# A change to a kernel

A Trainium2 kernel in Tile. Each change is traced through the code before it is run; then its result is given, and at the end why.

## The inputs

From the reference program:

~~~python
D_MODEL = 1024
BATCH = 1
SEQ = 512
DEPTH = 2
SB_HEADS = 4
SB_DIM = 64
DIFF_HEADS = 4
DIFF_QK_DIM = 64
DIFF_V_DIM = 2 * DIFF_QK_DIM
MLA_HEADS = 4
MLA_NOPE = 64
MLA_ROPE = 32
MLA_V = 64
MLA_Q_RANK = 256
MLA_KV_RANK = 128
MIX_WIDTH = SB_HEADS * SB_DIM + DIFF_HEADS * DIFF_V_DIM + MLA_HEADS * MLA_V
W_IN_SPLITS = (
    SB_HEADS * SB_DIM,
    SB_HEADS * SB_DIM,
    SB_HEADS * SB_DIM,
    DIFF_HEADS * 2 * DIFF_QK_DIM,
    DIFF_HEADS * 2 * DIFF_QK_DIM,
    DIFF_HEADS * DIFF_V_DIM,
    MLA_Q_RANK,
    MLA_KV_RANK,
    MLA_ROPE,
)
W_IN_COLS = sum(W_IN_SPLITS)
D_FF = 2816
PLE_DIM = 256
ROPE_THETA = 500000.0
PARTIAL_ROT = DIFF_QK_DIM // 4
Q_BLOCK = 128
EPS = 1e-6
kernel_name = 'hybrid_sb_diff_mla_macaron_trunk'
_drawn_inputs = setup_inputs
def setup_inputs(seed: int = 0) -> dict:
    key = jax.random.key(seed)
    ks = jax.random.split(key, 32)
    f32 = jnp.float32
    def w(k, shape, fan_in):
        return jax.random.normal(k, shape, f32) * (fan_in ** -0.5)
    def gain(k, shape):
        return 1.0 + 0.02 * jax.random.normal(k, shape, f32)
    L, D = DEPTH, D_MODEL
    return {
        'x': jax.random.normal(ks[0], (BATCH, SEQ, D), f32),
        'p': jax.random.normal(ks[1], (DEPTH, BATCH, SEQ, PLE_DIM), f32),
        'positions': jnp.broadcast_to(jnp.arange(SEQ, dtype=jnp.int32), (BATCH, SEQ)),
        'norm_ffn1': gain(ks[2], (L, D)),
        'w_ffn1_gu': w(ks[3], (L, D, 2 * D_FF), D),
        'w_ffn1_down': w(ks[4], (L, D_FF, D), D_FF),
        'norm_mix': gain(ks[5], (L, D)),
        'w_in': w(ks[6], (L, D, W_IN_COLS), D),
        'mla_q_norm': gain(ks[7], (L, MLA_Q_RANK)),
        'mla_w_uq': w(ks[8], (L, MLA_Q_RANK, MLA_HEADS * (MLA_NOPE + MLA_ROPE)), MLA_Q_RANK),
        'mla_kv_norm': gain(ks[9], (L, MLA_KV_RANK)),
        'mla_w_ukv': w(ks[10], (L, MLA_KV_RANK, MLA_HEADS * (MLA_NOPE + MLA_V)), MLA_KV_RANK),
        'diff_lambda_q1': 0.1 * jax.random.normal(ks[11], (L, DIFF_QK_DIM), f32),
        'diff_lambda_k1': 0.1 * jax.random.normal(ks[12], (L, DIFF_QK_DIM), f32),
        'diff_lambda_q2': 0.1 * jax.random.normal(ks[13], (L, DIFF_QK_DIM), f32),
        'diff_lambda_k2': 0.1 * jax.random.normal(ks[14], (L, DIFF_QK_DIM), f32),
        'diff_subln': gain(ks[15], (L, DIFF_V_DIM)),
        'w_out': w(ks[16], (L, MIX_WIDTH, D), MIX_WIDTH),
        'norm_ffn2': gain(ks[17], (L, D)),
        'w_ffn2_gu': w(ks[18], (L, D, 2 * D_FF), D),
        'w_ffn2_down': w(ks[19], (L, D_FF, D), D_FF),
        'norm_ple': gain(ks[20], (L, D)),
        'w_ple_gate': w(ks[21], (L, D, D), D),
        'w_ple_proj': w(ks[22], (L, PLE_DIM, D), PLE_DIM),
        'norm_final': gain(ks[23], (D,)),
    }
def setup_inputs(seed=0):
    import zlib
    import numpy as np
    out = dict(_drawn_inputs(seed))
    spreads = {}
    factors = {'norm_ffn1': 4.646,
     'mla_q_norm': 8.0,
     'mla_kv_norm': 8.0,
     'diff_subln': 15.041,
     'norm_ffn2': 6.753,
     'norm_ple': 64.0,
     'norm_final': 8.46}
    for name, (base, spread) in spreads.items():
        noise = np.random.default_rng([zlib.crc32(name.encode()), seed]).standard_normal(out[name].shape)
        drawn = base * np.exp(spread * noise) if base else spread * noise
        out[name] = __import__('jax').numpy.asarray(drawn.astype(out[name].dtype))
    for name, factor in factors.items():
        out[name] = (out[name] * factor).astype(out[name].dtype)
    return out
~~~

## The kernel

This version passes the check below. Parts that the changes do not touch are left out, as marked.

~~~python
import math
import numpy as np
import concourse.bass as bass
import concourse.bacc as bacc
import concourse.tile as tile
from concourse import mybir
from concourse.bass_utils import run_bass_kernel_spmd
F32 = mybir.dt.float32
F32R = mybir.dt.float32r
I32 = mybir.dt.int32
AF = mybir.ActivationFunctionType
ALU = mybir.AluOpType
AX = mybir.AxisListType
PSUM = bass.MemoryType.PSUM
P = 128
S = 512
D = 1024
KD = D // P
FF = 2816
NJ = FF // P
HALVES = ((0, 11), (11, 22))
DEPTH = 2
EPS = 1e-6
HALF_ROWS = (slice(0, S // 2), slice(S // 2, S))
NEG = -1.0e30
INV_D = [float.fromhex(v) for v in (
    '0x1.0000000000000p+0', '0x1.8d27600000000p-3', '0x1.3411900000000p-5', '0x1.ddee9e0000000p-8',
    '0x1.72ba420000000p-10', '0x1.1f91f00000000p-12', '0x1.be21880000000p-15', '0x1.5a0f4e0000000p-17')]
INV_M = [float.fromhex(v) for v in (
# ... lines 30 to 33 left out
ORDER = ('sb', 'df', 'sv', 'lat', 'dv', 'heads', 'o0', 'o2', 'pp', 'o6')
KINDS = ('sb', 'df', 'ml')
def _chunk_plan():
    plan = []
    def ffn(n):
        for lo, hi in HALVES:
            for j in range(lo, hi):
                plan.append((('g', n, j), KD * P))
                plan.append((('v', n, j), KD * P))
            for m in range(KD):
                plan.append((('dn', n, lo, m, 0), 6 * P))
                plan.append((('dn', n, lo, m, 1), 5 * P))
    ffn(1)
    def out(k0, k1):
        step = 8 // (k1 - k0)
        return [(('out', k0, k1, m, m + step), 1024) for m in range(0, KD, step)]
# ... lines 50 to 65 left out
PLAN = _chunk_plan()
WCOLS = sum(c for _, c in PLAN)
def _layer_weights(z, l):
    def kt(w):
        return w.reshape(-1, P, w.shape[1]).transpose(1, 0, 2)
# ... lines 71 to 82 left out
    sv = np.concatenate([win[:, :, 512:768], win[:, :, 2688:2720]], axis=2)
    parts = []
    for key, cols in PLAN:
        t = key[0]
# ... lines 87 to 108 left out
        else:
            w = pg[:, :, key[1] * P:(key[1] + 1) * P]
        parts.append(np.ascontiguousarray(w).reshape(-1))
        assert parts[-1].size == P * cols, key
    return np.concatenate(parts)
GAINS = (('norm_ffn1', 8), ('norm_mix', 8), ('norm_ffn2', 8), ('norm_ple', 8),
         ('mla_q_norm', 2), ('mla_kv_norm', 1), ('diff_subln', 1))
GCOL = {}
# ... lines 117 to 122 left out
NG = _c + 8
# ... lines 124 to 150 left out
def _pieces(v, n):
    out = []
    for i in range(n):
        if i == n - 1:
            out.append(float(np.float32(v)))
        else:
            e = math.floor(math.log2(abs(v))) - 11
            p = math.floor(v / 2.0 ** e) * 2.0 ** e
            out.append(p)
            v -= p
    return out
class Clock:
    def __init__(self):
        self.now = {'PE': 0.0, 'DVE': 0.0, 'ACT': 0.0, 'DMA': 0.0}
        self.written, self.used, self.free = {}, {}, {}
    @staticmethod
    def name(ap):
        return ap.tensor.name
    def ready(self, ap, engine=None):
        t, by = self.written.get(self.name(ap), (0.0, engine))
        return t + (0.0 if by == engine else 0.2 if by == 'PE' else 0.13)
    def start(self, engine, outs, ins):
        return max([self.now[engine]] + [self.ready(a, engine) for a in ins]
                   + [self.free.get(self.name(a), 0.0) for a in outs])
    def run(self, engine, cost, outs, ins, after=0.0):
        end = self.start(engine, outs, ins) + cost
        self.now[engine] = end
        for a in outs:
            self.written[self.name(a)] = (max(end + after, self.written.get(self.name(a), (0.0,))[0]), engine)
        for a in outs + ins:
            self.used[self.name(a)] = max(end + after, self.used.get(self.name(a), 0.0))
class Meter:
    def __init__(self, eng, clock, name):
        self.eng, self.clock, self.name = eng, clock, name
    def __getattr__(self, method):
        f = getattr(self.eng, method)
        def call(*args, **kw):
            r = f(*args, **kw)
            aps = [(k, v) for k, v in list(enumerate(args)) + list(kw.items()) if hasattr(v, 'tensor')]
            outs = [v for k, v in aps if k in (0, 'out', 'accum_out')]
            ins = [v for k, v in aps if k not in (0, 'out', 'accum_out')]
            self.clock.run(self.name, self.cost(method, outs, ins, args), outs, ins)
            return r
        return call
    def cost(self, method, outs, ins, args):
        n = 1
        for d in outs[0].shape[1:]:
            n *= d
        if self.name == 'PE':
            if method == 'transpose':
                return 0.84e-3 * n
            return 0.42e-3 * n * (4 if ins[-1].dtype == F32 else 1)
        if self.name == 'ACT':
            return 0.06 + 0.84e-3 * n + (0.09 if len(ins) > 1 else 0.0)
        fast = method in ('tensor_scalar', 'tensor_copy') and ins[0].space != PSUM
        return 0.07 + (0.53e-3 if fast else 1.04e-3) * n
class Engines:
    def __init__(self, nc):
        self.clock = Clock()
        self.vector = Meter(nc.vector, self.clock, 'DVE')
        self.scalar = Meter(nc.scalar, self.clock, 'ACT')
        self.tensor = Meter(nc.tensor, self.clock, 'PE')
        self.gpsimd, self.sync = nc.gpsimd, nc.sync
class Norm:
    def __init__(self, body, name, l, operands=True):
        self.b, self.name, self.l, self.operands = body, name, l, operands
        self.x, self.ss, self.last = [], None, None
    def take(self, k):
        if self.operands:
            self.operand(k)
        self.square(k)
    def operand(self, k):
        b = self.b
        if k % 4 == 0:
            self.xh, self.xl = b.quad(name='xh'), b.quad(name='xl')
        xh, xl = self.xh[:, k % 4], self.xl[:, k % 4]
        b.split(xh, xl, b.res[k], b.gain(self.name, self.l, k))
        self.x.append((xh, xl))
    def square(self, k, cols=slice(None)):
        b = self.b
        if self.operands or k < KD - 1:
            sq = b.t2(name='sq')[:, cols]
            b.nc.scalar.activation(sq, b.res[k][:, cols], AF.Square)
        if k == 0:
            self.ss = sq
        elif not self.operands and k == KD - 1:
            self.last = b.t2(name='sql') if self.last is None else self.last
            b.nc.scalar.activation(self.last[:, cols], b.res[k][:, cols], AF.Square)
        else:
            ss = self.ss[:, cols]
            b.nc.vector.tensor_tensor(out=ss, in0=ss, in1=sq, op=ALU.add)
    def rstd(self):
        if self.ss is None:
            for k in range(KD):
                self.square(k)
        return self.b.rsqrt(self.b.colsum([self.ss]), D)
SETS = {AF.Silu: 'silu_and_others', AF.Sin: 'silu_and_others', AF.Sigmoid: 'sigmoid_and_others',
        AF.Exp: 'natural_log_exp_and_others', AF.Ln: 'natural_log_exp_and_others'}
BIAS = 0.5
WARM = 14
WINDOW = 4
BANKS = {'bank': 4, 'bank2': 4}
class Body:
    def __init__(self, tc, ctx, a, out, depth=DEPTH):
        self.tc, self.nc, self.a, self.out, self.depth = tc, Engines(tc.nc), a, out, depth
        self.bare = tc.nc
        pool = lambda name, bufs, **kw: ctx.enter_context(tc.tile_pool(name=name, bufs=bufs, **kw))
        self.const = pool('const', 1)
        self.wp = pool('wp', 2)
        self.quads = pool('quads', 10)
        self.temps = pool('temps', 18)
        self.pairs = pool('pairs', 5)
        self.dram = pool('dram', 1, space=bass.MemoryType.DRAM)
        self.stage = pool('stage', 8)
        self.act_set, self.act_load, self.act_users = None, None, []
        self.small = pool('small', 24)
        self.ps = pool('ps', BANKS['bank'], space=PSUM)
        self.ps2 = pool('ps2', BANKS['bank2'], space=PSUM)
        self.any_bank = 0
        self.slots = {kind: [None] * n for kind, n in BANKS.items()}
        self.held = {kind: set() for kind in BANKS}
        self.chunks = [(l, key, cols) for l in range(depth) for key, cols in PLAN]
        self.offs, o = [], 0
        for l in range(depth):
            o = 0
            for _, cols in PLAN:
                self.offs.append(o)
                o += P * cols
        self.fetched, self.loaded, self.next_fetch, self.next_load, self.next_use = {}, {}, 0, 0, 0
    def t2(self, shape=(P, S), dt=F32, name='t2'):
        return self.temps.tile(list(shape), dt, name=name, tag='t2')
    def quad(self, shape=(P, 4, S), dt=F32R, name='q8'):
        return self.quads.tile(list(shape), dt, name=name, tag='q8')
    def sm(self, w=1, name='sm'):
        return self.small.tile([P, w], F32, name=name, tag='sm')
    def act(self, out, in_, func, **kw):
        order = mybir.DependencyInfo(mybir.DependencyClass.NoSync, mybir.DependencyReason.DATA)
        if self.act_set != SETS[func]:
            self.act_set = SETS[func]
            self.act_load = self.bare.scalar.preload_act_table_set(self.act_set)
            self.nc.clock.now['ACT'] += 1.28
            for u in self.act_users:
                self.tc.add_manual_dep(self.act_load.ins, u.ins.name, order, reason='tables')
            self.act_users = []
        i = self.nc.scalar.activation(out, in_, func, **kw)
        self.tc.add_manual_dep(i.ins, self.act_load.ins.name, order, reason='tables')
        self.act_users = self.act_users[-23:] + [i]
    def slot(self, kind):
        used = self.nc.clock.used
        return min((used.get(n, 0.0), i) for i, n in enumerate(self.slots[kind]) if n not in self.held[kind])
    def bank(self, name='bank', kind='bank', hold=False):
        ps = (self.ps if kind == 'bank' else self.ps2).tile([P, S], F32, name=name, tag=kind)
        t, i = self.slot(kind)
        self.slots[kind][i] = ps.tensor.name
        self.nc.clock.free[ps.tensor.name] = t + 0.13
        if hold:
            self.held[kind].add(ps.tensor.name)
        return ps
    def bank2(self, name='bank', hold=False):
        return self.bank(name, 'bank2', hold)
    def done(self, ps):
        for held in self.held.values():
            held.discard(ps.tensor.name)
    @staticmethod
    def at_once(steps):
        while True:
            try:
                next(steps)
            except StopIteration as e:
                return e.value
    def room(self, kind):
        while len(self.held[kind]) >= BANKS[kind]:
            yield 'blocked'
        yield from self.after(self.slot(kind)[0] + 0.13)
    def when(self, *aps):
        yield from self.after(max(self.nc.clock.ready(a) for a in aps))
    def after(self, t):
        if self.nc.clock.now['PE'] < t:
            yield t
    def either(self, name='bank'):
        self.any_bank = (self.any_bank + 1) % 8
        return self.bank(name) if (self.any_bank + 1) * BANKS['bank'] // 8 > self.any_bank * BANKS['bank'] // 8 \
            else self.bank2(name)
    def lighter(self, out, in_):
        c = self.nc.clock
        t = {e: c.start(e, [out], [in_]) + m.cost('tensor_copy', [out], [in_], ())
             for e, m in (('ACT', self.nc.scalar), ('DVE', self.nc.vector))}
        t['DVE'] += BIAS
        return min(t, key=t.get)
    def copy(self, out, in_, scale=None):
        nc = self.nc
        if self.lighter(out, in_) == 'ACT':
            if scale is None:
                nc.scalar.copy(out=out, in_=in_)
            else:
                nc.scalar.activation(out, in_, AF.Copy, scale=scale)
        elif scale is None:
            nc.vector.tensor_copy(out, in_)
        else:
            nc.vector.tensor_scalar(out, in_, scale, None, op0=ALU.mult)
    def st2(self, dt=F32, name='st'):
        return self.stage.tile([P, S], dt, name=name, tag='st')
    def move(self, out, in_, queue=None):
        as_f32 = lambda a: a.bitcast(F32) if a.dtype == F32R else a
        (queue or self.nc.sync).dma_start(out=as_f32(out), in_=as_f32(in_))
        self.nc.clock.run('DMA', 0.5, [out], [in_], 4.6)
    def fetch(self, i, half=None):
        l, key, cols = self.chunks[i]
        if i not in self.fetched:
            self.fetched[i] = self.wp.tile([P, cols], F32, name='raw', tag='raw')
        raw, o = self.fetched[i], self.offs[i]
        c = slice(0, cols) if half is None else slice(half * cols // 2, (half + 1) * cols // 2)
        src = self.a['wts'][l, o:o + P * cols].rearrange('(p c) -> p c', p=P)
        self.nc.sync.dma_start(out=raw[:, c], in_=src[:, c])
    def split_to(self, i):
        while self.next_load <= i:
            n = self.next_load
            while self.next_fetch <= min(n + 1, len(self.chunks) - 1):
                self.fetch(self.next_fetch)
                self.next_fetch += 1
            hi = self.wp.tile([P, self.chunks[n][2]], F32R, name='whi', tag='whi')
            lo = self.wp.tile([P, self.chunks[n][2]], F32R, name='wlo', tag='wlo')
            raw = self.fetched.pop(n)
            half = self.chunks[n][2] // 2
            for c in (slice(0, half), slice(half, None)) if n == 0 else (slice(None),):
                self.split(hi[:, c], lo[:, c], raw[:, c])
            self.loaded[n] = (hi, lo)
            self.next_load += 1
    def weights(self, l, key, ahead=2):
        i = self.next_use
        last = len(self.chunks) - 1
        assert self.chunks[i][:2] == (l, key), (self.chunks[i], l, key)
        self.split_to(min(i + ahead, last))
        self.next_use += 1
        return self.loaded.pop(i)
    def mm3(self, ps, wh, wl, xh, xl, start, stop):
        mm = self.nc.tensor.matmul
        mm(ps, wh, xh, start=start, stop=False)
        mm(ps, wh, xl, start=False, stop=False)
        mm(ps, wl, xh, start=False, stop=stop)
    def split(self, hi, lo, src, scale=None):
        nc = self.nc
        self.copy(hi, src, scale)
        if scale is None:
            nc.vector.tensor_tensor(out=lo, in0=src, in1=hi.bitcast(F32), op=ALU.subtract)
        else:
            nc.vector.scalar_tensor_tensor(lo, src, scale, hi.bitcast(F32), op0=ALU.mult, op1=ALU.subtract)
    def colsum(self, tiles, kind='bank'):
        ps = self.bank('sum', kind, hold=True)
        for i, t in enumerate(tiles):
            self.nc.tensor.matmul(ps, self.ones, t, start=i == 0, stop=i == len(tiles) - 1)
        return ps
    def rsqrt_steps(self, ps, n, y=None, t=None):
        nc = self.nc
        y = self.t2(name='ry') if y is None else y
        t = self.t2(name='rt') if t is None else t
        self.act(y, ps, AF.Ln, scale=1.0 / n, bias=self.eps)
        self.act(y, y, AF.Exp, scale=-0.5)
        nc.scalar.activation(t, y, AF.Square)
        yield from self.when(t)
        nc.vector.scalar_tensor_tensor(t, ps, n * EPS, t, op0=ALU.add, op1=ALU.mult)
        nc.vector.tensor_scalar(t, t, -0.5 / n, 1.5, op0=ALU.mult, op1=ALU.add)
        nc.vector.tensor_tensor(out=t, in0=y, in1=t, op=ALU.mult)
        self.done(ps)
        return t
    def rsqrt(self, ps, n):
        return self.at_once(self.rsqrt_steps(ps, n))
    def gain(self, name, l, k):
        c = GCOL[name, l] + k
        return self.gains[:, c:c + 1]
    def setup(self):
        nc, a = self.nc, self.a
        self.gains = self.const.tile([P, NG], F32, name='gains')
        nc.gpsimd.dma_start(out=self.gains, in_=a['gains'])
        self.ones = self.const.tile([P, P], F32, name='ones')
        nc.vector.memset(self.ones, 1.0)
        warm = self.bank('warm')
        for _ in range(WARM):
            nc.tensor.matmul(warm[:, 0:P], self.ones, self.ones, start=True, stop=True)
        self.next_fetch = 1
        self.res = [self.const.tile([P, S], F32, name=f'res{k}') for k in range(KD)]
        for k in range(KD):
            if k in (0, 2):
                self.fetch(0, k // 2)
            nc.sync.dma_start(out=self.res[k], in_=a['xT'][k * P:(k + 1) * P, :])
            if k == 6:
                self.fetch(1)
                self.next_fetch = 2
        cst = self.cst = self.const.tile([P, 8 + P + P + S + 4 * P], F32, name='cst')
        self.cc = cst[:, 0:8]
        self.ident = cst[:, 8:8 + P]
        self.m_strict = cst[:, 8 + P:8 + 2 * P]
        self.m_incl = cst[:, 8 + 2 * P:8 + 2 * P + S]
        self.spread = cst[:, 8 + 2 * P + S:].rearrange('p (h m) -> p h m', h=4)
        self.eps = self.const.tile([P, 1], F32, name='eps')
        nc.vector.memset(self.eps, EPS)
    def setup_late(self):
        nc, a = self.nc, self.a
        nc.sync.dma_start(out=self.cst, in_=a['cst'])
        posi = self.t2(dt=I32, name='posi')
        nc.gpsimd.dma_start(out=posi, in_=a['pos'].broadcast_to([P, S]))
        pos = self.t2(name='pos')
        nc.vector.tensor_copy(pos, posi)
        tabs = []
        for c in (0, 4):
            s, co = self.sincos(pos, self.cc[:, c:c + 1])
            st = self.const.tile([P, S], F32, name=f'sin{c}')
            nc.vector.tensor_scalar(st, s, self.cc[:, c + 1:c + 2], None, op0=ALU.mult)
            ct = self.const.tile([P, S], F32, name=f'cos{c}')
            nc.vector.tensor_copy(ct, co)
            tabs.append((ct, st))
        self.rope_d, self.rope_m = tabs
        lam = self.const.tile([P, self.depth], F32, name='lam')
        lv = self.t2((P, DEPTH * 4 * 64), name='lv')
        nc.gpsimd.dma_start(out=lv, in_=a['lam'].broadcast_to([P, DEPTH * 4 * 64]))
        lv = lv.rearrange('p (l f d) -> p l f d', l=DEPTH, f=4)
        pr = self.t2((P, DEPTH, 2, 64), name='lpr')
        for i in range(2):
            nc.vector.tensor_tensor(out=pr[:, :, i], in0=lv[:, :, 2 * i], in1=lv[:, :, 2 * i + 1], op=ALU.mult)
        dot = self.sm(DEPTH * 2, name='ldot')
        nc.vector.tensor_reduce(out=dot, in_=pr.rearrange('p l f d -> p (l f) d'), axis=AX.X, op=ALU.add)
        self.act(dot, dot, AF.Exp)
        self.sub_gain = self.const.tile([P, self.depth], F32, name='sub_gain')
        for l in range(self.depth):
            li = 0.8 - 0.6 * math.exp(-0.3 * l)
            nc.vector.tensor_tensor(out=lam[:, l:l + 1], in0=dot[:, 2 * l:2 * l + 1],
                                    in1=dot[:, 2 * l + 1:2 * l + 2], op=ALU.subtract)
            nc.vector.tensor_scalar(lam[:, l:l + 1], lam[:, l:l + 1], li, None, op0=ALU.add)
            nc.vector.tensor_scalar(self.sub_gain[:, l:l + 1], self.gain('diff_subln', l, 0), 1.0 - li, None,
                                    op0=ALU.mult)
        self.lam = lam
    def sincos(self, pos, inv):
        nc = self.nc
        v, g = nc.vector, nc.gpsimd
        magic = 1.5 * 2.0 ** 23
        r, n, lo, t = (self.t2(name='sc') for _ in range(4))
        v.tensor_scalar(r, pos, inv, None, op0=ALU.mult)
        first = True
        for scale in (2.0 ** 11, 1.0):
            pc = _pieces(2.0 * math.pi * scale, 4)
            v.tensor_scalar(n, r, 1.0 / (2.0 * math.pi * scale), magic, op0=ALU.mult, op1=ALU.add)
            v.tensor_scalar(n, n, -magic, None, op0=ALU.add)
            for i, c in enumerate(pc):
                if i < 2:
                    v.scalar_tensor_tensor(r, n, -c, r, op0=ALU.mult, op1=ALU.add)
                elif first:
                    v.tensor_scalar(lo, n, -c, None, op0=ALU.mult)
                    first = False
                else:
                    v.scalar_tensor_tensor(lo, n, -c, lo, op0=ALU.mult, op1=ALU.add)
        v.tensor_tensor(out=r, in0=r, in1=lo, op=ALU.add)
        lim = 3.1415925
        v.tensor_scalar(r, r, -lim, lim, op0=ALU.max, op1=ALU.min)
        s, c = self.t2(name='sin'), self.t2(name='cos')
        self.act(s, r, AF.Sin)
        nc.scalar.activation(t, r, AF.Abs)
        v.tensor_scalar(t, t, -1.0, math.pi / 2.0, op0=ALU.mult, op1=ALU.add)
        self.act(c, t, AF.Sin)
        return s, c
    def ffn(self, l, n, norm, nxt, hook=None):
        nc = self.nc
        x, r = norm.x, None
        for half, (lo, hi) in enumerate(HALVES):
            hid = []
            for q in range(3):
                w = min(4, hi - lo - 4 * q)
                hh, hl = self.quad(name='hh'), self.quad(name='hl')
                hid += [(hh[:, i], hl[:, i]) for i in range(w)]
            for j in range(lo, hi):
                banks = []
                for t in 'gv':
                    wh, wl = self.weights(l, (t, n, j))
                    ps = self.either(t)
                    for k in range(KD):
                        c = slice(k * P, (k + 1) * P)
                        self.mm3(ps, wh[:, c], wl[:, c], x[k][0], x[k][1], k == 0, k == KD - 1)
                    banks.append(ps)
                if r is None:
                    r = norm.rstd()
                g, s, v = self.t2(name='g'), self.t2(name='s'), self.t2(name='v')
                nc.vector.tensor_tensor(out=g, in0=banks[0], in1=r, op=ALU.mult)
                self.act(s, g, AF.Silu)
                nc.vector.tensor_tensor(out=v, in0=banks[1], in1=r, op=ALU.mult)
                nc.vector.tensor_tensor(out=v, in0=v, in1=s, op=ALU.mult)
                self.split(hid[j - lo][0], hid[j - lo][1], v)
                if hook and half == 0 and j == lo + 2:
                    hook()
            for m in range(KD):
                ps = self.either('dn')
                k = 0
                for part in range(2):
                    wh, wl = self.weights(l, ('dn', n, lo, m, part))
                    for i in range(6 - part):
                        c = slice(i * P, (i + 1) * P)
                        self.mm3(ps, wh[:, c], wl[:, c], hid[k][0], hid[k][1], k == 0, k == 10)
                        k += 1
                nc.vector.scalar_tensor_tensor(self.res[m], ps, 0.5, self.res[m], op0=ALU.mult, op1=ALU.add)
                if half == 1:
                    nxt.take(m)
    def proj_t(self, l, key, x, box):
        yield from self.room('bank')
        wh, wl = self.weights(l, key)
        yield from self.when(wh, wl)
        ps = self.bank('pt')
        for k in range(KD):
            c = slice(k * P, (k + 1) * P)
            self.mm3(ps, wh[:, c], wl[:, c], x[k][0], x[k][1], k == 0, k == KD - 1)
            if k % 2:
                yield 'go'
        box.append(ps)
    def proj_n(self, l, keys, x, n):
        while self.held['bank']:
            yield 'blocked'
        yield from self.room('bank')
        banks = [self.bank('pn', hold=True) for _ in range(4)]
        for key in keys:
            wh, wl = self.weights(l, key)
            yield from self.when(wh, wl)
            for k in range(key[1], key[2]):
                c = slice((k - key[1]) * n, (k - key[1] + 1) * n)
                for t in range(4):
                    ts = slice(t * P, (t + 1) * P)
                    xh, xl = x[k][0][:, ts], x[k][1][:, ts]
                    mm = self.nc.tensor.matmul
                    mm(banks[t][:, 0:n], xh, wh[:, c], start=k == 0, stop=False)
                    mm(banks[t][:, 0:n], xh, wl[:, c], start=False, stop=False)
                    mm(banks[t][:, 0:n], xl, wh[:, c], start=False, stop=k == KD - 1)
                    if t % 2:
                        yield 'go'
        return banks
    def stack_q(self, st, kind, q, h0):
        qh, ql = self.t2(dt=F32R, name='qh'), self.t2(dt=F32R, name='ql')
        self.split(qh, ql, q)
        def move():
            yield from self.when(qh, ql)
            for h in range(2):
                rows = slice(64 * h, 64 * h + 64)
                t = self.t2(dt=F32R, name='qs')
                self.move(t[0:64], qh[rows])
                self.move(t[64:128], ql[rows])
                st['q', kind, h0 + h] = t
        self.spawn(move())
    def stack_k(self, st, kind, k, h0):
        parts = self.t2(dt=F32R, name='kh'), self.t2(dt=F32R, name='kl')
        self.split(parts[0], parts[1], k)
        def move():
            yield from self.when(*parts)
            for h in range(2):
                rows = slice(64 * h, 64 * h + 64)
                dup = []
                for p in parts:
                    t = self.t2(dt=F32R, name='kdup')
                    self.move(t[0:64], p[rows])
                    self.move(t[64:128], p[rows])
                    dup.append(t)
                st['k', kind, h0 + h] = dup
        self.spawn(move())
    def scores(self, st, kind, h, qt):
        while ('q', kind, h) not in st or ('k', kind, h) not in st:
            yield 'blocked'
        qs, (khh, kll) = st['q', kind, h], st['k', kind, h]
        yield from self.when(qs, khh, kll)
        yield from self.room('bank2')
        ps = self.bank2('sc', hold=True)
        q0 = qt * P
        o = ps[:, 0:S - q0]
        self.nc.tensor.matmul(o, qs[:, q0:q0 + P], khh[:, q0:], start=True, stop=False)
        self.nc.tensor.matmul(o, qs[:, q0:q0 + P], kll[:, q0:], start=False, stop=True)
        return o
    def transposed(self, at, qt, a):
        nb = 4 - qt
        yield from self.when(a)
        yield from self.room('bank2')
        ps = self.bank2('tr')
        for b in range(nb):
            self.nc.tensor.transpose(ps[:, b * P:(b + 1) * P], a[:, b * P:(b + 1) * P], self.ident)
        src = ps[:, 0:nb * P].rearrange('p (b q) -> p b q', b=nb)
        sl = (slice(None), slice(qt, 4), slice(qt * P, (qt + 1) * P))
        self.copy(at[sl], src)
    def weighted(self, ps, at, v):
        for kt in (3, 2, 1, 0):
            n = (kt + 1) * P
            self.nc.tensor.matmul(ps[:, 0:n], v(kt), at[:, kt, 0:n], start=kt == 3, stop=kt == 0)
    def rotate(self, ps, tabs, apart, c=None):
        nc = self.nc
        sw = self.t2(name='rs')
        c = self.t2(name='rc') if c is None else c
        for g in range(0, P, apart):
            o = g ^ apart
            nc.scalar.copy(out=sw[g:g + apart], in_=ps[o:o + apart])
        nc.vector.tensor_tensor(out=c, in0=ps, in1=tabs[0], op=ALU.mult)
        nc.vector.tensor_tensor(out=sw, in0=sw, in1=tabs[1], op=ALU.mult)
        nc.vector.tensor_tensor(out=c, in0=c, in1=sw, op=ALU.add)
        return c
    def masked(self, ps, n, scale):
        z, nm = self.st2(name='e')[:, 0:n], self.sm(name='nm')
        self.nc.vector.tensor_tensor_reduce(out=z, in0=ps, in1=self.m_incl[:, 0:n], scale=-scale, scalar=3.0e38,
                                            op0=ALU.add, op1=ALU.min, accum_out=nm)
        self.done(ps)
        return z, nm
# ... lines 651 to 724 left out
    def latent_ops(self, h, lat):
        lq, lk = lat
        pair, odd = h // 2, h % 2
        rows = slice(64 * odd, 64 * odd + 64)
        a, b = (slice(0, 64), slice(64, P))
        q, k = self.t2(name='qlat'), self.t2(name='klat')
        self.move(q[a], lq[rows, pair])
        self.move(q[b], lq[64 * pair:64 * pair + 64, 2])
        self.move(k[a], lk[rows, pair])
        self.move(k[b], lq[rows, 3])
        return q, k
    def diff_qk(self, l, x, st):
        st['scratch'] = s = self.dram.tile([2, 2, 64, 8, S], F32, name='scratch', tag='scratch')
        for m in range(4):
            for i, c in enumerate((768, 1280)):
# ... lines 740 to 748 left out
                self.spawn(self.store(s, m, i, (hi, lo), st))
    def store(self, s, m, i, parts, st):
        yield from self.when(*parts)
        for p, t in enumerate(parts):
            self.move(s[i, p, 16 * m:16 * m + 16].rearrange('d c t -> (d c) t'), t)
        st['stored'] = st.get('stored', 0) + 1
    def diff_ops(self, st, h):
        s, hc = st['scratch'], slice(2 * h, 2 * h + 2)
        a, b = slice(0, 64), slice(64, P)
        q, kh, kl = (self.pairs.tile([P, 2, S], F32R, name='dops', tag='pr') for _ in range(3))
        self.move(q, s[0, :, :, hc].rearrange('p d c t -> (p d) c t'), self.nc.gpsimd)
        for t, half, p in ((kh, a, 0), (kh, b, 0), (kl, a, 1), (kl, b, 1)):
            self.move(t[half], s[1, p, :, hc], self.nc.gpsimd)
        for c in range(2):
            st['q', 'df', 2 * h + c], st['k', 'df', 2 * h + c] = q[:, c], (kh[:, c], kl[:, c])
    def out_proj(self, l, k0, k1, mixed, nxt=None):
        step = 8 // (k1 - k0)
        for m0 in range(0, KD, step):
            wh, wl = self.weights(l, ('out', k0, k1, m0, m0 + step))
            for m in range(m0, m0 + step):
                yield from self.room('bank')
                ps = self.bank('wo')
                for k in range(k0, k1):
# ... lines 772 to 775 left out
                    yield 'go'
                self.nc.vector.tensor_tensor(out=self.res[m], in0=ps, in1=self.res[m], op=ALU.add)
                if nxt:
                    nxt.take(m)
# ... lines 780 to 801 left out
    def sb_stage(self, st, h, qt):
        nc = self.nc
        n = S - qt * P
        z = yield from self.scores(st, 'sb', h, qt)
        nc.vector.tensor_tensor(out=z[:, 0:P], in0=z[:, 0:P], in1=self.m_strict, op=ALU.add)
        run, beta = self.st2(name='run')[:, 0:n], self.st2(name='beta')[:, 0:n]
        self.act(run, z, AF.Sigmoid, scale=-0.125)
        self.act(beta, z, AF.Sigmoid, scale=0.125)
        self.done(z)
        yield from self.when(run)
# ... lines 812 to 815 left out
    def diff_stage(self, st, l, h, qt):
# ... lines 817 to 823 left out
        for c, (e, nm) in enumerate(z):
            yield from self.when(e, nm)
            self.act(e, e, AF.Exp, scale=-1.0, bias=nm, accum_out=sm[:, c:c + 1])
        (e0, _), (e1, _) = z
        yield from self.when(sm)
        nc.vector.reciprocal(r, sm)
        nc.vector.tensor_tensor(out=r[:, 1:2], in0=r[:, 1:2], in1=self.lam[:, l:l + 1], op=ALU.mult)
        yield from self.when(r)
# ... lines 832 to 835 left out
    def mla_stage(self, st, h, qt):
# ... lines 837 to 846 left out
        sm, r = self.sm(name='sum'), self.sm(name='rec')
        self.act(e, e, AF.Exp, scale=-1.0, bias=nm, accum_out=sm)
        yield from self.when(sm)
        nc.vector.reciprocal(r, sm)
        yield from self.when(r)
        self.copy(e, e, r)
# ... lines 853 to 864 left out
        mh, ml = self.t2(dt=F32R, name='mh'), self.t2(dt=F32R, name='ml')
        self.split(mh, ml, ps)
        self.done(ps)
        st['mixed'][tile0 + h // 2] = (mh, ml)
    def diff_finish(self, st, h, at):
        while 'dv' not in st:
            yield 'blocked'
        yield from self.when(at, st['dv'])
        yield from self.room('bank2')
        ps = self.bank2('dav')
        self.weighted(ps, at, lambda kt: st['dv'][:, kt, h * P:(h + 1) * P])
        o, sq = self.t2(name='do'), self.t2(name='dsq')
        self.copy(o, ps)
        yield from self.when(o)
        self.nc.scalar.activation(sq, o, AF.Square)
        st['do'].append((o, sq))
    def diff_norm(self, st, l):
        nc = self.nc
        while len(st['do']) < 4:
            yield 'blocked'
        yield from self.when(*(sq for _, sq in st['do']))
        yield from self.room('bank2')
        ps = self.bank2('dss', hold=True)
        for h in range(4):
            nc.tensor.matmul(ps[32 * h:32 * h + 32], self.ones[:, 0:32], st['do'][h][1], start=True, stop=True)
        rr = yield from self.rsqrt_steps(ps, P)
        yield from self.when(rr)
        banks = {}
        for h in range(4):
            o = st['do'][h][0]
            for i in (h, h + 1) if h % 2 == 0 else ():
                yield from self.room('bank2')
                banks[i] = self.bank2('drr')
            for i in (h, h + 1) if h % 2 == 0 else ():
                r = slice(32 * i, 32 * i + 32)
                nc.tensor.matmul(banks[i], self.spread[r, i], rr[r], start=True, stop=True)
            nc.vector.tensor_tensor(out=o, in0=o, in1=banks[h], op=ALU.mult)
            mh, ml = self.t2(dt=F32R, name='mh'), self.t2(dt=F32R, name='ml')
            self.split(mh, ml, o, self.sub_gain[:, l:l + 1])
            st['mixed'][2 + h] = (mh, ml)
            yield 'go'
    def until(self, gen, mark):
        for y in gen:
            if y == mark:
                return
            yield y
    def spawn(self, thread, before=None):
        self.threads.insert(self.threads.index(before) if before else 0, thread)
    def weave(self, threads):
        self.threads, now, wait, idle = threads, self.nc.clock.now, {}, 0
        while threads:
            for t in threads:
                if wait.get(t, 0.0) > now['PE']:
                    continue
                y = next(t, 'end')
                if y == 'end':
                    threads.remove(t)
                elif y == 'blocked':
                    continue
                elif y != 'go':
                    wait[t] = y
                    if y > now['PE']:
                        continue
                idle = 0
                break
            else:
                idle += 1
                times = [wait[t] for t in threads if wait.get(t, 0.0) > now['PE']]
                assert times or idle < 3, 'no thread can go on'
                if times and idle > 1:
                    now['PE'], idle = min(times), 0
    def mixing(self, l, norm, nxt):
        nc = self.nc
        st = {'mixed': {}, 'do': []}
        x = norm.x
        def start():
            r = None
            for c in range(4):
                box = []
                yield from self.proj_t(l, ('in', c * P), x, box)
                if r is None:
                    r = st['r'] = norm.rstd()
                t = self.t2(name='sbqk')
                nc.vector.tensor_tensor(out=t, in0=box[0], in1=r, op=ALU.mult)
                (self.stack_q, self.stack_k)[c // 2](st, 'sb', t, 2 * (c % 2))
            st['rope'] = []
            for tab in self.rope_d:
                t = self.t2(name='rot')
                nc.vector.tensor_tensor(out=t, in0=tab, in1=r, op=ALU.mult)
                st['rope'].append(t)
            yield from self.room('bank')
            ps = self.bank('rt')
            for t in range(4):
                nc.tensor.transpose(ps[:, t * P:(t + 1) * P], r[:, t * P:(t + 1) * P], self.ident)
            rt = st['rt'] = self.sm(4, name='rt')
            nc.vector.tensor_copy(rt, ps.rearrange('p (t c) -> p t c', t=4)[:, :, 0])
        def sb_v():
            rt = st['rt']
            vs = self.quad((P, 4, 256), F32, name='vs')
            pe = st['pe'] = self.temps.tile([P, 4, P], F32, name='pe', tag='t2')
            nc.gpsimd.memset(pe, 0.0)
            banks = yield from self.proj_n(l, [('sv', 0, 3), ('sv', 3, 6), ('sv', 6, 8)], x, 288)
            for t in range(4):
                self.copy(vs[:, t], banks[t][:, 0:256], rt[:, t:t + 1])
                src = banks[t][:, 256:288].rearrange('p (x i) -> p x i', x=2)
                for odd in range(2):
                    half = pe[:, t, 64 * odd:64 * odd + 64].rearrange('p (x o i) -> p x o i', x=2, o=2)
                    self.copy(half[:, :, odd], src, rt[:, t:t + 1])
                self.done(banks[t])
            st['vs'] = vs
        def diff_v():
            dv = self.quad(dt=F32, name='dv')
            banks = yield from self.proj_n(l, [('dv', k, k + 2) for k in range(0, KD, 2)], x, 512)
            for t in range(4):
                self.copy(dv[:, t], banks[t], st['rt'][:, t:t + 1])
                self.done(banks[t])
            st['dv'] = dv
        stages = [(kind, h, qt) for kind in KINDS for h in range(4) for qt in (3, 2, 1, 0)]
        under_way = []
        def scores():
            for kind, h, qt in stages:
                while len(under_way) >= WINDOW:
                    yield 'blocked'
                if kind == 'sb':
                    stage = self.sb_stage(st, h, qt)
                elif kind == 'df':
                    while st.get('stored') != 8:
                        yield 'blocked'
                    if h == 0 and qt == 3:
                        self.diff_ops(st, 0)
                    elif h < 3 and qt == 1:
                        self.diff_ops(st, h + 1)
                    stage = self.diff_stage(st, l, h, qt)
                else:
                    while 'lat' not in st:
                        yield 'blocked'
                    for i in range(min(h + 2, 4) if qt == 3 else 0):
                        if ('ops', i) not in st:
                            st['ops', i] = self.latent_ops(i, st['lat'])
                    stage = self.mla_stage(st, h, qt)
                under_way.append((kind, h, qt))
                self.spawn(stage, scores)
                yield 'go'
        def values():
            for kind, h, qt in stages:
                while ('weights', kind, h, qt) not in st:
                    yield 'blocked'
                if qt == 3:
                    at = self.quad(dt=F32, name='at')
                yield from self.transposed(at, qt, st.pop(('weights', kind, h, qt)))
                under_way.pop(0)
                yield 'go'
                if qt == 0:
                    if kind == 'df':
                        finish = self.diff_finish(st, h, at)
                    elif h % 2 == 0:
                        even = at
                        continue
                    else:
                        finish = self.join_heads(st, h - 1, (even, at), 'vs' if kind == 'sb' else 'vm',
                                                 0 if kind == 'sb' else 6)
                    self.spawn(finish, values)
                    yield 'go'
        def out(k0, k1):
            while any(k not in st['mixed'] for k in range(k0, k1)):
                yield 'blocked'
            yield from self.out_proj(l, k0, k1, st['mixed'], nxt if ORDER[-1] == f'o{k0}' else None)
        steps = {
            'sb': start, 'sv': sb_v, 'dv': diff_v,
            'lat': lambda: self.latents(l, x, st), 'heads': lambda: self.latent_heads(l, st),
            'df': lambda: self.diff_qk(l, x, st), 'pp': lambda: self.ple_proj(l, st),
            'o0': lambda: out(0, 2), 'o6': lambda: out(6, 8), 'o2': lambda: out(2, 6),
        }
        def fill():
            for step in ORDER:
                yield from steps[step]()
        values, scores = values(), scores()
        st['scores'] = scores
        self.weave([values, self.diff_norm(st, l), scores, fill()])
        return st['ple']
    def ple(self, l, proj, norm, nxt):
        nc = self.nc
        x, r = norm.x, None
        for m in range(KD):
            wh, wl = self.weights(l, ('pg', m))
            ps = self.either('pg')
            for k in range(KD):
                c = slice(k * P, (k + 1) * P)
                self.mm3(ps, wh[:, c], wl[:, c], x[k][0], x[k][1], k == 0, k == KD - 1)
            if r is None:
                r = norm.rstd()
            parts = (slice(0, S),) if m < KD - 1 or nxt.operands else HALF_ROWS
            t = self.t2(name='gate')
            for c in parts:
                nc.vector.tensor_tensor(out=t[:, c], in0=ps[:, c], in1=r[:, c], op=ALU.mult)
                self.act(t[:, c], t[:, c], AF.Sigmoid)
            for c in parts:
                nc.vector.tensor_tensor(out=t[:, c], in0=t[:, c], in1=proj[m][:, c], op=ALU.mult)
                nc.vector.tensor_tensor(out=self.res[m][:, c], in0=t[:, c], in1=self.res[m][:, c], op=ALU.add)
                if len(parts) > 1:
                    nxt.square(m, c)
            if len(parts) == 1:
                nxt.take(m)
    def final(self, norm):
        nc = self.nc
        steps = []
        y, r = self.t2(name='ry'), self.t2(name='rt')
        for c in HALF_ROWS:
            ps = self.bank('sum')[:, c]
            nc.tensor.matmul(ps, self.ones, norm.ss[:, c], start=True, stop=False)
            nc.tensor.matmul(ps, self.ones, norm.last[:, c], start=False, stop=True)
            steps.append(self.rsqrt_steps(ps, D, y[:, c], r[:, c]))
        while steps:
            steps = [s for s in steps if next(s, None) is not None]
        for k in range(KD):
            t = self.t2(name='fin')
            nc.vector.scalar_tensor_tensor(t, self.res[k], self.gain('norm_final', 0, k), r, op0=ALU.mult,
                                           op1=ALU.mult)
            nc.sync.dma_start(out=self.out[k * P:(k + 1) * P, :], in_=t)
    def run(self):
        norm = lambda name, l, **kw: Norm(self, name, l, **kw)
        self.setup()
        n1 = norm('norm_ffn1', 0)
        self.split_to(0)
        for k in range(KD):
            n1.operand(k)
        for l in range(self.depth):
            nm, n2, npl = (norm(n, l) for n in ('norm_mix', 'norm_ffn2', 'norm_ple'))
            self.ffn(l, 1, n1, nm, hook=self.setup_late if l == 0 else None)
            proj = self.mixing(l, nm, n2)
            self.ffn(l, 2, n2, npl)
            n1 = norm('norm_ffn1', l + 1) if l + 1 < self.depth else norm('norm_final', 0, operands=False)
            self.ple(l, proj, npl, n1)
        self.final(n1)
def body(tc, a, out, depth=DEPTH):
    from contextlib import ExitStack
    with ExitStack() as ctx:
        Body(tc, ctx, a, out, depth).run()
def kernel(**inputs):
    z = {k: np.asarray(v) for k, v in inputs.items()}
    arrays = _layout(z)
    nc = bacc.Bacc('TRN2', target_bir_lowering=False, num_devices=1)
    aps = {k: nc.dram_tensor(f'in_{k}', v.shape, mybir.dt.from_np(v.dtype), kind='ExternalInput').ap()
           for k, v in arrays.items()}
    out = nc.dram_tensor('out', (D, S), F32, kind='ExternalOutput').ap()
    with tile.TileContext(nc) as tc:
        body(tc, aps, out)
    r = run_bass_kernel_spmd(nc, [{f'in_{k}': v for k, v in arrays.items()}], core_ids=[0])
    return np.ascontiguousarray(r.results[0]['out'].T[::-1])[None]
~~~

## The check

Each version is built for the chip and then run in the instruction-level simulator with its race detector on. The run must end, and the outputs must be finite and agree with the reference within bounds. A version can fail by a data race, a semaphore race, a deadlock, NaN or inf, wrong values, a read of memory that it has not written, or a refusal by the build. The simulator fills memory that was never written with NaN and refuses most reads of bytes that still belong to an earlier tile. Tile gives a tile its slot at its first write; tiles of one tag take their slots in the order in which the code first writes them, while other ready work may be reordered; a deadlock over slots is found when the kernel is built.

## Change 1, to the kernel above

~~~diff
--- before.py
+++ after.py
@@ -1057,9 +1057,17 @@
             t = self.t2(name='gate')
             for c in parts:
                 nc.vector.tensor_tensor(out=t[:, c], in0=ps[:, c], in1=r[:, c], op=ALU.mult)
-                self.act(t[:, c], t[:, c], AF.Sigmoid)
+                if len(parts) == 1:
+                    self.act(t[:, c], t[:, c], AF.Sigmoid)
+                else:
+                    self.act(t[:, c], t[:, c], AF.Exp, scale=-1.0)
             for c in parts:
-                nc.vector.tensor_tensor(out=t[:, c], in0=t[:, c], in1=proj[m][:, c], op=ALU.mult)
+                if len(parts) == 1:
+                    nc.vector.tensor_tensor(out=t[:, c], in0=t[:, c], in1=proj[m][:, c], op=ALU.mult)
+                else:
+                    nc.vector.tensor_scalar(t[:, c], t[:, c], 1.0, None, op0=ALU.add)
+                    nc.vector.reciprocal(t[:, c], t[:, c])
+                    nc.vector.tensor_tensor(out=t[:, c], in0=t[:, c], in1=proj[m][:, c], op=ALU.mult)
                 nc.vector.tensor_tensor(out=self.res[m][:, c], in0=t[:, c], in1=self.res[m][:, c], op=ALU.add)
                 if len(parts) > 1:
                     nxt.square(m, c)
~~~

### Trace

1. The diff in order, all inside `ple`.
   - Hunk line 1: the activation on `t[:, c]` stays `AF.Sigmoid` when `len(parts) == 1` and becomes `AF.Exp` with `scale=-1.0` otherwise. It touches the tag `t2` tile `gate` in place and the activation table set.
   - Hunk line 2: for two parts, `tensor_scalar(... 1.0, None, op0=ALU.add)` and `reciprocal` in place on `t[:, c]` precede the multiply with `proj[m][:, c]`. No new tile, bank, tag or DMA appears.

2. When does the new branch run? `parts = (slice(0, S),) if m < KD - 1 or nxt.operands else HALF_ROWS`. For l=0, `nxt` is `norm('norm_ffn1', 1)` with operands True, so m=0..7 all have one part. For l=1, `nxt` is `norm_final` with `operands=False`; m=0..6 have one part and only m=7 takes two, columns 0:256 and 256:512. The branch therefore executes once, with two halves.

3. Arithmetic: the old value is sigmoid(g). The new one is exp(-g), then 1+exp(-g), then its reciprocal, which is sigmoid(g). `scale=-1.0` matches the Trainium skill's ScalarE page, out = func(scale * in + bias). The sign is right, and the residual update reads the same product.

4. Could Exp overflow? `norm_ple` gains are about 64 times a value near 1, and `w_ple_gate` is scaled by 1024^-0.5. The normalised row has rms about 1, so the gate preactivation has standard deviation near 64. Is `ps` times `r` that quantity? The operand is `b.split(xh, xl, b.res[k], b.gain(...))`, that is res times gain, and `r` is the rsqrt of the mean square; the product is the normalised, gained row through the weight. Summed over 1024 terms with weight variance 1/1024, the variance is about 64² = 4096.

5. The fp32 limit: exp(-g) exceeds the largest finite value, about 3.4e38, at -g > 88.72. With deviation 64, that threshold is 1.386 deviations, a tail near 0.083. The m=7 tile has 128 × 512 = 65536 elements, so about 5400 elements have g below -88.7. This holds for all ordinary draws; even a deviation of 40 would leave hundreds.

6. What follows such an element? Exp gives +inf in the tile `t`. Then 1 + inf = inf, the reciprocal gives 0, and 0 times `proj` gives 0, equal to what sigmoid yields to within fp32. The output could therefore stay finite. Does inf on the way count? The check says the outputs must be finite, and that a version also fails by "NaN or inf" among data race, deadlock and the rest; inf in an intermediate SBUF tile is such an occurrence. The earlier code avoids it: Sigmoid is bounded, and every other Exp printed has a bounded argument, `bias=nm` with `scale=-1.0` after a min reduction, or -0.5 times a Ln. The masks use `NEG = -1.0e30`, not infinity.

7. Could saturation of the table keep it finite? The ScalarE page in the Trainium skill describes clamping and special results for infinite inputs, but gives no finite ceiling for exp; it says exp "overflows far positive". A plain exponential in fp32 gives inf at 89 and above. A reciprocal of inf also need not be exactly 0 in an iterative divide, though the mathematical value is 0.

8. Table ordering: for m=7 the first half's `act(..., AF.Exp)` moves `act_set` from `sigmoid_and_others` to `natural_log_exp_and_others`. `SETS[AF.Exp]` exists, and `act` adds dependences from the new load to earlier users and from the activation to the load. The second half reuses it. `final` then uses Ln and Exp of the same set, so the load moves earlier and one is saved. The Square activations go through `nc.scalar` directly, as before. No cycle: the new load depends only on earlier users.

9. Slots and hazards: `t` is written by `tensor_tensor`, read and written by Exp, then by three vector instructions, and read by the residual add; Tile orders each in-place pair. All operands are fp32 in SBUF, from partition 0, same quadrant; `reciprocal` in place on VectorE is legal, and 1.0 is an immediate. The Clock model sees `tensor_scalar` and `reciprocal` with ordinary costs, and `nxt.square` still follows the residual write.

10. Weighing: races, slots, tables and legality close. The formula is exact algebra, but about 8 percent of the last gate tile's entries are expected above the fp32 exponent range. The expected first fault is inf written by the m=7 `AF.Exp`, certain on every schedule with these gains; the remaining doubt is whether an inf that the reciprocal folds to zero is caught.

Verdict before the run: it produces NaN or inf (chance of passing: 24 in 100).

### Result

The version produced NaN or inf.

~~~text
NonfiniteError: dt.float32@gate_15435_set:[[512, 128], [1, 256]]_acted has 2915 nonfinite elements, 8.8958740234375%
~~~

## Trying a fix

Steps 5 and 6 found this fault. The tile `gate_15435` is the m=7 `t`; its pattern of 128 rows by 256 columns is one half of 32768 elements, and 2915 of them, 8.896 percent, are nonfinite after `AF.Exp`. The repair must bound the exponent's argument before `AF.Exp`.

~~~diff
--- before.py
+++ after.py
@@ -1061,4 +1061,5 @@
                     self.act(t[:, c], t[:, c], AF.Sigmoid)
                 else:
+                    nc.vector.tensor_scalar(t[:, c], t[:, c], -80.0, None, op0=ALU.max)
                     self.act(t[:, c], t[:, c], AF.Exp, scale=-1.0)
             for c in parts:
~~~

With g at least -80, exp(-g) is at most about 5.5e34, the sum stays finite and its reciprocal, about 1.8e-35, is a normal fp32 number. Clamped entries change the gate by less than 2e-35. The maximum works in place on VectorE, adds no tile, and Tile orders it between the multiply and the activation. The remaining risk is the accuracy of Exp with the reciprocal against the bounds, over one tile of eight. Chance of passing: 94 in 100.

The patched version passed the check.

The run confirms that bounding g at -80 removes the nonfinite values and that the outputs stay within the bounds; the patched version was not run on a chip. The patch cures the fault and keeps Exp, add and reciprocal. It gives up the sigmoid's true values below g = -80, all under 2e-35, and adds one VectorE instruction per half. No other printed Exp needs the same bound.

## Why change 1 failed

The rule that decides the case comes from the check and the message: an inf that an activation writes on the way fails the version, even if later operations would fold it. Before the change `AF.Sigmoid` protected these lines, being bounded for every g. The Trainium skill's ScalarE page says exp "overflows far positive", so a chip would likely overflow too; whether its output would be harmed is not settled.

The trace in hindsight. The forecast before the first run was right. Steps 4 and 5 decided it. Step 5's "about 5400 elements" is for both halves, 65536 × 0.083; the message stops at one half.

Step 6's claim that "every other Exp printed has a bounded argument" is false as it is explained there: `self.act(dot, dot, AF.Exp)` in `setup_late` has neither `bias=nm` nor a Ln behind it. Its argument is merely small, a sum of 64 products of 0.1-scaled normals. Step 8's "one is saved" is also false: before the change the set of Ln and Exp was loaded once in `final`, and after it that same load comes at m=7 and `final` needs none, so the load only moves earlier. Step 9's "All operands are fp32 in SBUF" is false for the `tensor_tensor` that it names first, which reads `ps`, a PSUM bank, as it did before the change; where `proj[m]` lies rests on lines left out. None of these touches the verdict.

The first result settles the doubts of steps 6 and 7: inf in an intermediate counts, and the simulated exp does not saturate to a finite value. The value of reciprocal(inf) stays open, since the patched version never forms it.

To carry over. When a sigmoid is rewritten as the reciprocal of 1 + exp(-x), estimate the range of x from the input scales and gains against the fp32 limit of about 88.7, and bound x first where it can pass that limit, since the check rejects an inf in an intermediate even if the next operations would fold it to 0.
